# A change to a kernel

A Trainium2 kernel in raw Bass. Each change is traced through the code before it is run; then its result is given, and at the end why.

## The inputs

From the reference program:

~~~python
D_MODEL = 1024
BATCH = 1
SEQ = 512
DEPTH = 1
CHUNK = 64
Q_BLOCK = 128
SB_WIDTH = D_MODEL // 2
SB_HEAD_DIM = 64
SB_HEADS = SB_WIDTH // SB_HEAD_DIM
ML_WIDTH = D_MODEL - SB_WIDTH
ML_HEADS = 4
ML_HEAD_DIM = ML_WIDTH // ML_HEADS
MIX_WIDTH = SB_WIDTH + ML_WIDTH
CONV_WIDTH = 4
IN_SIZES = (SB_WIDTH, SB_WIDTH, SB_WIDTH, 2 * ML_WIDTH, ML_WIDTH, ML_WIDTH, ML_HEADS, ML_HEADS)
IN_WIDTH = 3 * SB_WIDTH + 4 * ML_WIDTH + 2 * ML_HEADS
PEER_HEADS = 8
PEER_NKEYS = 128
PEER_EXPERTS = PEER_NKEYS * PEER_NKEYS
PEER_TOPK = 16
PEER_QDIM = 256
PEER_HALF = PEER_QDIM // 2
PEER_TOKEN_BLOCK = 128
N_MOD = 6
EPS = 1e-6
DEPTH_2 = 2
N_META = 16
EPS_2 = 1e-5
N_A_LAYERS = DEPTH_2 // 2
N_B_LAYERS = DEPTH_2 - N_A_LAYERS
DIFF_HEAD_DIM = 64
DIFF_HEADS = D_MODEL // (2 * DIFF_HEAD_DIM)
DIFF_V_DIM = 2 * DIFF_HEAD_DIM
ROPE_THETA = 500000.0
ROT_DIM = DIFF_HEAD_DIM // 4
MLA_HEADS = D_MODEL // 64
MLA_NOPE = 64
MLA_ROPE = 32
MLA_V = 64
Q_LORA = 3 * D_MODEL // 8
CONV_W = 3
def setup_inputs(seed=0):
    out = dict(first_inputs(seed))
    for name, value in second_inputs(seed + 1).items():
        if name != "x":
            out[name + "_2"] = value
    return out
def setup_inputs(seed=0):
    import zlib
    import numpy as np
    out = dict(_drawn_inputs(seed))
    spreads = {}
    factors = {'g_norm1': 3.521,
     'b_igate': 64.0,
     'g_q_sb': 5.896,
     'g_k_sb': 5.667,
     'g_out_sb': 3.327,
     'g_out_ml': 4.29,
     'a_lambda_q1_2': 8.0,
     'a_sub_norm_2': 3.963,
     'kv_norm_2': 8.0,
     'kv_a_norm_2': 8.0,
     'b_attn_norm_2': 8.0,
     'b_q_a_norm_2': 8.0,
     'ffn_norm_2': 3.373,
     'ffn_conv_b_2': 8.0,
     'final_norm_2': 8.071}
    for name, (base, spread) in spreads.items():
        noise = np.random.default_rng([zlib.crc32(name.encode()), seed]).standard_normal(out[name].shape)
        drawn = base * np.exp(spread * noise) if base else spread * noise
        out[name] = __import__('jax').numpy.asarray(drawn.astype(out[name].dtype))
    for name, factor in factors.items():
        out[name] = (out[name] * factor).astype(out[name].dtype)
    return out
~~~

## The kernel

This version passes the check below. Parts that the changes do not touch are left out, as marked.

~~~python
from contextlib import ExitStack
import math
import numpy as np
import concourse.bass as bass
from concourse import mybir
F32 = mybir.dt.float32
F32R = mybir.dt.float32r
U32 = mybir.dt.uint32
BF16 = mybir.dt.bfloat16
ALU = mybir.AluOpType
ACT = mybir.ActivationFunctionType
AX = mybir.AxisListType.X
P = 128
D = 1024
DC = D // P
# ... lines 16 to 33 left out
KR_ROPE = 3 * QK_TILES + 3
# ... lines 35 to 37 left out
ROPE_STEPS = 2 + PER_ROPE
# ... lines 39 to 42 left out
D_FF = 2816
FC = D_FF // P
CONV2 = 3
CHUNK = 64
EPS1, EPS2 = 1e-6, 1e-5
LAM_INIT = 0.8 - 0.6 * math.exp(-0.3 * 0)
BIG = 1e30
LOWEST = -3.0e38
SLOT = 1024
RING = 4
STAGES = [("qk_sb", 2), ("v_sb", 1), ("qk_ml", 2), ("v_ml", 1),
          ("o_ml", 1),
          ("w_out", 2), ("peer_q", 4), ("experts_u", 16), ("experts", 48), ("v_diff", 2), ("qk_diff", 4), ("o_diff", 2),
          ("ffn0", 12), ("mla", 4), ("o_mla", 2), ("ffn1", 12)]
TURN = {}
_t = 0
for _n, _k in STAGES:
    TURN[_n] = _t
    _t += _k
TURNS = _t
FFN_PARTS = (6, 6, 6, 4)
FFN_FIRST = (0, 6, 12, 18)
LIVE = 12
HALVES = 2 * RING
PASS_UNITS = 12
PRODUCTS = ("A11", "A22", "S1", "A12", "S2", "S4", "S3")
SUMS = ("S3", "S1", "S2", "S4")
KEPT = ("A11", "S1", "S2", "S3")
def ffn_units():
# ... lines 72 to 78 stand in the diff
        units += [("S4", f), ("S3", f)]
        for _ in range(behind):
            units.append(("out", out))
            out += 1
    units.append(("A22", FC - 1))
    for o in range(out, DC * FC // 4):
        units.append(("out", o))
    return units
FFN_UNITS = ffn_units()
NUNITS = len(FFN_UNITS)
UNIT = {u: m for m, u in enumerate(FFN_UNITS)}
OUT_SLOTS = DC * FC // 8
TAIL_SLOT = 3 * PASS_UNITS // 2
RING_SLOTS = 2 * FC + OUT_SLOTS - TAIL_SLOT
ADDS = len(FFN_PARTS) * DC
LATER = NUNITS - RING_SLOTS
VEC = {}
VECS = [("b_ada", 6 * DC), ("g_norm1", DC), ("conv_w", DC * CONV1), ("g_q_sb", 1), ("g_k_sb", 1),
        ("g_out_sb", 4), ("g_out_ml", 4), ("g_norm2", DC), ("b_igate", 1), ("b_fgate", 1),
        ("w_gates", DC * 36), ("a_attn_norm", DC), ("lambdas", 4), ("a_sub_norm", 1), ("kv_norm", DC),
        ("kv_a_norm", KVC), ("b_attn_norm", DC), ("b_q_a_norm", QC), ("ffn_norm", 2 * DC),
        ("ffn_conv_w", 2 * FC * CONV2), ("ffn_conv_b", 2 * FC), ("final_norm", DC), ("eps", 2)]
NVEC = 0
for _n, _k in VECS:
    VEC[_n] = NVEC
    NVEC += _k
# ... lines 105 to 129 left out
class Norm:
# ... lines 131 to 135 left out
    def __init__(self, groups, tokens, bank=None, merged=None):
# ... lines 137 to 148 left out
        self.rooted = Norm.groups
# ... lines 150 to 159 left out
def build(nc, c_d, ada_d, stream, ffn_out_d, consts_d, vecs_d, tables_d, x_d, keys_d, u_rows, v_rows, chunks_d, act_d, gates_d, out_d):
    with ExitStack() as ctx:
# ... lines 162 to 209 left out
        def col(name, i=0, rows=P):
            return vec[0:rows, VEC[name] + i:VEC[name] + i + 1]
# ... lines 212 to 359 left out
        def part_of(f):
            return next(p for p in reversed(range(len(FFN_PARTS))) if f >= FFN_FIRST[p])
        def gated_at(f):
            p = part_of(f)
            return p % 2 * (LIVE // 2) + f - FFN_FIRST[p]
        def half_of(w, m):
            return w[:, m % HALVES // 2, m % 2 * BANK:(m % 2 + 1) * BANK]
        def out_block(o, i):
            p = o // PASS_UNITS
            n = 4 * (o - p * PASS_UNITS) + i
            return p, n // FFN_PARTS[p], n % FFN_PARTS[p]
        def out_unit(p, t):
            n = FFN_PARTS[p]
            return UNIT["out", p * PASS_UNITS + (t * n + n - 1) // 4]
        def outs_within(first, end):
            return [(p, t) for p in range(len(FFN_PARTS)) for t in range(DC) if first <= out_unit(p, t) < end]
# ... lines 376 to 385 left out
        def raw_half(k, m):
            kind, i = FFN_UNITS[m]
            if kind in ("S2", "S4"):
                return s_sum[k][kind == "S4"]
            if kind == "S3":
                return s_sum[k][2 + i % 2]
            if kind == "S1":
                return ring[:, (2 * i + 1) % RING, 0:BANK]
            if kind == "out":
                q = i // 2
                src = out_raw[k][out_buffer(q)] if q < TAIL_SLOT else ring[:, (2 * FC + q - TAIL_SLOT) % RING, :]
                return src[:, i % 2 * BANK:(i % 2 + 1) * BANK]
            s = (2 * i + (kind == "A22")) % RING
            return ring[:, s, BANK:] if kind in ("A12", "A22") else ring[:, s, 0:BANK]
# ... lines 400 to 407 left out
        def sb_seen(g, s):
            qs = [q for q in SB_QUERIES[g] if q >= s]
            first = SB_SLOTS[g].index((s, qs[0]))
            step = qs[1] - qs[0] if len(qs) == 2 else 1
            return first, len(qs), slice(qs[0], qs[-1] + 1, step)
# ... lines 413 to 439 left out
        slot_used = sem("slot_used")
# ... lines 441 to 449 left out
        rstd_ready = sem("rstd_ready")
# ... lines 451 to 542 left out
        silu_high = sem("silu_high")
# ... lines 544 to 548 left out
        joined = sem("joined")
# ... lines 550 to 582 left out
        s_lat = Split(n_lat)
# ... lines 584 to 598 left out
        def wait(eng, s, value):
            if not isinstance(value, int) or value > 0:
                eng.wait_ge(s, value)
        def turns(eng, n, body):
# ... lines 603 to 605 left out
            elif n > 2:
# ... lines 607 to 610 left out
        def norm_sums(pe, n, lhsT, only=None):
# ... lines 612 to 632 left out
        def norm_root(act, n, g, scale, eps):
# ... lines 634 to 637 left out
            act.activation(r if n.T == SEQ else split(r), ms_psum(n, gi), ACT.Ln,
                           bias=col("eps", eps), scale=scale).then_inc(ln_done, 1)
            act.wait_ge(ln_done, gi + 1)
            act.activation(r, r, ACT.Exp, scale=-0.5).then_inc(rstd_ready, 1)
# ... lines 642 to 646 left out
        def merged_add(dve, n, k):
            total = sq_sums[0 if n is n_diff else 1]
            dve.wait_ge(sq_ready, n.q0 + k + 1)
            if k > 1:
                dve.wait_ge(sq_added, n.a0 + k - 1)
            other = total if k > 1 else sq2[:, (n.q0 + k - 1) % 2, :]
            dve.tensor_tensor(total, sq2[:, (n.q0 + k) % 2, :], other, ALU.add).then_inc(sq_added, 1)
# ... lines 654 to 662 left out
        def scaled_low(dve, sp, c, gain, high=h_hi, low=h_lo):
            dve.wait_ge(h_hi_ready, sp.q0 + c + 1)
            dve.scalar_tensor_tensor(low[:, c, :], x[:, c, :], gain, high[:, c, :], ALU.mult, ALU.subtract)\
                .then_inc(h_split, 1)
        def norm_rstd(act, n, src, scale, eps, ready=None, behind=None):
            k = 0
            for g in range(len(n.chunks) + 1):
# ... lines 670 to 673 left out
                if g:
                    norm_root(act, n, g - 1, scale, eps)
                    if behind is not None:
                        behind(g - 1)
        def exp_log(act):
            act.preload_act_table_set("natural_log_exp_and_others")
        def norm_apply(dve, n, src, gain, dst, only=None):
            for g, group in enumerate(n.chunks):
# ... lines 682 to 684 left out
                dve.wait_ge(rstd_ready, gi + 1)
# ... lines 686 to 689 left out
        def split_normed(dve, sp, src, gain, shift=None):
# ... lines 691 to 693 left out
            dve.wait_ge(rstd_ready, gi + 1)
# ... lines 695 to 747 left out
        def span(eng, lo, hi, body):
# ... lines 749 to 753 left out
            elif hi > lo:
# ... lines 755 to 767 left out
                eng.wait_ge(slot_used, used(MLA_TURN, ROPE_SLOT + t // 2))
            else:
                eng.wait_ge(head_made, 6 + t // 2 + 1)
        def value_made(eng, i):
            if i % 5 == 4:
                eng.wait_ge(slot_used, used(MLA_TURN, V_SLOT + i // 5))
            else:
                eng.wait_ge(head_made, 8 + 4 * (i // 5) + i % 5 + 1)
        def query_made(eng, pr):
            if pr % 2:
                eng.wait_ge(slot_used, used(MLA_TURN, Q_SLOT + pr // 2))
            else:
                eng.wait_ge(head_made, 16 + pr // 2 + 1)
        def query_pair(pr):
            return (3 + pr) % 4
        def value_rows(i):
            b = i % 5
            return (0, META) if b == 0 else (META + (b - 1) * P, META + b * P)
        def unit0(k):
            return TURN[f"ffn{k}"] * RING + k * LATER
        def y_count(k, c):
            return k * 3 * (DC // 2) + 3 * (c // 2) + c % 2 + 1
        def t_count(k, j, i):
            return k * 5 * (DC // 2) + 5 * j + i + 1
        def ring_loads(k, j):
            return 16 * (TURN[f"ffn{k}"] + j // RING + 1)
        def out_loads(k, q):
            first = (15, 3)[out_buffer(q)] * k
            return 16 * (first + (q + 1 if q < PASS_UNITS else 13 + (q - PASS_UNITS) // 2 if q % 2 == 0 else (q - 13) // 2 + 1))
        def s_count(k, kind, f):
            return k * len(SUMS) * FC + len(SUMS) * f + SUMS.index(kind) + 1
        def raw_loaded(eng, k, m):
            kind, i = FFN_UNITS[m]
            if kind in SUMS:
                eng.wait_ge(s_added, s_count(k, kind, i))
            elif kind == "out" and i // 2 < TAIL_SLOT:
                eng.wait_ge(out_in[out_buffer(i // 2)], out_loads(k, i // 2))
            else:
                j = 2 * FC + i // 2 - TAIL_SLOT if kind == "out" else 2 * i + (kind == "A22")
                eng.wait_ge(slot_loaded[j % RING], ring_loads(k, j))
        block = ctx.enter_context(nc.Block())
        @block.sync
        def _(sp):
            for s in range(RING):
                if s == 2:
                    sp.dma_start(const[:, 0:P], consts_d[:, 0:P]).then_inc(x_in, 16)
                    sp.dma_start(vec[:, :], vecs_d).then_inc(const_in, 16)
                    sp.wait_ge(ada_in[3], 16)
                sp.dma_start(ring[:, s, :], stream[s]).then_inc(slot_loaded[s], 16)
            def load_turns(first, end):
                with sp.Fori(first, end) as i:
                    for s in range(RING):
                        sp.wait_ge(lo_ready, i * RING + (s + 1 - RING + ahead(first)))
                        sp.dma_start(ring[:, s, :], stream[bass.ds(i * RING + s, 1), :, :]
                                     .rearrange("o p n -> (o p) n")).then_inc(slot_loaded[s], 16)
            def released(j):
                if j >= 2 * FC:
                    return UNIT["out", 2 * (TAIL_SLOT + j - 2 * FC) + 1] + 1
                return UNIT[("A12", "A22")[j % 2], j // 2] + 1
            def load_ring(k, j):
                if j < RING:
                    sp.wait_ge(lo_ready, used(ffn_behind(k), j))
                else:
                    sp.wait_ge(lo_ready, unit0(k) + released(j - RING))
                    if j < 2 * FC + RING:
                        sp.wait_ge(s_added, s_count(k, "S4", (j - RING) // 2))
                sp.dma_start(ring[:, j % RING, :], stream[TURN[f"ffn{k}"] * RING + j]).then_inc(slot_loaded[j % RING], 16)
            def load_out(k, q):
                if q == 0:
                    sp.wait_ge(slot_used, used(ffn_behind(k), RING - 1))
                elif q == PASS_UNITS + 1:
                    sp.wait_ge(slot_used, unit0(k) + UNIT["out", 2 * PASS_UNITS - 1] + 1)
                else:
                    before = q - 1 if q <= PASS_UNITS else q - 2
                    sp.wait_ge(lo_ready, unit0(k) + UNIT["out", 2 * before + 1] + 1)
                sp.dma_start(out_raw[k][out_buffer(q)], ffn_out_d[k * TAIL_SLOT + q])\
                    .then_inc(out_in[out_buffer(q)], 16)
            def load_ffn(k):
                taken = 0
                load_ring(k, 0)
                for f in range(FC):
                    load_ring(k, 2 * f + 1)
                    load_ring(k, 2 * f + 2)
                    while taken < TAIL_SLOT and UNIT["out", 2 * taken] < UNIT["S3", f] + 2:
                        load_out(k, taken)
                        taken += 1
                for q in range(taken, TAIL_SLOT):
                    load_out(k, q)
                for j in range(2 * FC + 1, RING_SLOTS):
# ... lines 857 to 859 left out
            for s in range(RING):
                sp.wait_ge(lo_ready, unit0(0) + released(2 * FC + s))
# ... lines 862 to 865 left out
        def _(pe):
# ... lines 867 to 875 left out
            def tile1(name, turn, s, bank, between=None):
                split_wait(pe, name, turn, s)
                for c in range(DC):
# ... lines 879 to 881 left out
                    if between is not None:
                        between(c)
            def first_tiles(name, sp, part, between=None):
                for s in range(2):
                    split_wait(pe, name, TURN[name], s)
                for c in range(DC):
# ... lines 888 to 892 left out
                    if between is not None:
                        between(c)
# ... lines 895 to 999 left out
            for h in range(SB_HEADS):
# ... lines 1001 to 1013 left out
                elif h <= ML_HEADS:
# ... lines 1015 to 1020 left out
                elif h % 2:
# ... lines 1022 to 1037 left out
            for h in range(ML_HEADS):
# ... lines 1039 to 1044 left out
                elif h >= 2:
# ... lines 1046 to 1102 left out
            def tile_u(name, turn, s, bank, between=None):
                split_wait(pe, name, turn, s)
                for c in range(DC):
# ... lines 1106 to 1108 left out
                    if between is not None:
                        between(c)
            def early_tile(j, s, between=None):
                wait(pe, gelu_done, j * RING + (s - 1))
                tile_u("experts_u", j + TURN["experts_u"], s, 4 + s % 2, between=between)
# ... lines 1114 to 1178 left out
            for c in range(DC):
                for b in range(TB):
                    if b:
                        pe.wait_ge(y_kept, 2 * b)
                    elif T_BANKS[c] not in (4, 5):
# ... lines 1184 to 1194 left out
            def tile2(name, turn, s, pair, src=(h_hi, h_lo), spans=((0, HALF), (HALF, L)), between=None):
                split_wait(pe, name, turn, s)
                for c in range(DC):
                    if between and c == 3:
                        between()
# ... lines 1200 to 1217 left out
            def project(t):
                if t == 0:
                    pe.wait_ge(v_taken, 4)
                elif t == 1:
                    pe.wait_ge(v_taken, 10)
                elif t == 2:
# ... lines 1224 to 1226 left out
                tile2("qk_diff", TURN["qk_diff"] + t // RING, t % RING, qk_tile(t)[1],
                      between=(lambda: rotate(t - 1)) if t in (1, 2) else None)
# ... lines 1229 to 1235 left out
            def values(half):
                for s in range(RING):
# ... lines 1238 to 1255 left out
                    if half == 0 and s == 2:
                        pe.wait_ge(rstd_ready, n_diff.rooted)
# ... lines 1258 to 1346 left out
            for u in range(n + 3):
# ... lines 1348 to 1351 left out
                elif h == D_LAST and b == 1:
# ... lines 1353 to 1371 left out
            def ffn(k, n, sp):
                halves = FFN_HALVES[k]
                width = halves[0][1] - halves[0][0]
                U0, C0, F0 = unit0(k), k * len(KEPT) * FC, k * FC
# ... lines 1376 to 1387 left out
                    pe.wait_ge(h_split, sp.q0 + 2 * j + 1)
                def odd(j):
                    pe.wait_ge(h_split, sp.q0 + 2 * j + 2)
                def mixed_halves(j):
                    pe.wait_ge(t_made, t_count(k, j, 4))
                def combined(i):
                    return lambda j: (t_hi[k][j][:, i, 0:width], t_lo[k][j][:, i, 0:width])
                def out_part(m, o):
                    w = half_of(w_hi, m), half_of(w_lo, m)
                    for i in range(4):
                        p, t, j = out_block(o, i)
                        f = FFN_FIRST[p] + j
                        if t == 0:
                            pe.wait_ge(gated_split, F0 + f + 1)
                        if j == 0:
                            if p == 0 and t < 2:
                                pe.wait_ge(ln_done, n.rooted)
                                pe.wait_ge(o_added, k * DC + DC)
                            else:
                                pe.wait_ge(ffn_added, added(k, p, t) - 2)
                        g = gated_hi[k][gated_at(f)], gated_lo[k][gated_at(f)]
                        for q, (u, v) in enumerate(three(g, (w[0][:, i * P:(i + 1) * P], w[1][:, i * P:(i + 1) * P]))):
                            for b, (lo, hi) in enumerate(((META, L),) if k else halves):
                                last = pe.matmul(ps[:, 2 * (t % 2) + b, 0:hi - lo], u, v[:, lo:hi], start=j == 0 and q == 0,
                                                 stop=j == FFN_PARTS[p] - 1 and q == 2)
                    last.then_inc(slot_used, 1)
                for m, (kind, f) in enumerate(FFN_UNITS):
                    pe.wait_ge(lo_ready, U0 + m + 1)
                    if kind == "A11":
                        wait(pe, joined, 5 * F0 + 5 * f - 5)
                        product(m, bank_a(f), lambda j: tokens(2 * j, 0), even, True, False)
                    elif kind == "S1":
                        wait(pe, joined, 5 * F0 + 5 * f - 3)
                        product(m, BANK_C, lambda j: tokens(2 * j, 1), even, True, False)
                    elif kind == "A12":
                        wait(pe, joined, 5 * F0 + 5 * f - 4)
                        product(m, BANK_B, lambda j: tokens(2 * j + 1, 0), odd, True, True)
                    elif kind == "S2":
                        pe.wait_ge(p_kept, C0 + 4 * f + 1)
                        product(m, bank_a(f), combined(1), mixed_halves, False, False)
                    elif kind == "S4":
                        pe.wait_ge(p_kept, C0 + 4 * f + 2)
                        product(m, BANK_C, lambda j: tokens(2 * j + 1, 1), odd, False, True)
                    elif kind == "S3":
                        pe.wait_ge(p_kept, C0 + 4 * f + 3)
                        product(m, bank_a(f), combined(0), mixed_halves, False, False)
                    elif kind == "A22":
                        pe.wait_ge(p_kept, C0 + 4 * f + 4)
                        product(m, bank_a(f), combined(2), mixed_halves, False, True)
                    else:
                        out_part(m, f)
                    if m == UNIT["S2", 0]:
                        merged_sum(pe, n)
            ffn(0, n_ffn0, s_ffn0)
            def latent_sum(c):
                if c == 5:
                    pe.wait_ge(ffn_added, ADDS)
                    merged_sum(pe, n_lat)
            def latent_slot(k):
                split_wait(pe, "mla", MLA_TURN + k // RING, k % RING)
            first_tiles("mla", s_lat, lambda s, c, pair: part2(s, c, 2 + pair), latent_sum)
            tile2("mla", MLA_TURN, 2, 0)
            pe.wait_ge(h_split, s_hq.done)
            pe.wait_ge(lat_taken, 1)
            tile2("mla", MLA_TURN, 3, 2, (hq_hi, hq_lo))
            pe.wait_ge(ln_done, n_lat.rooted)
# ... lines 1454 to 1464 left out
            for pr in range(HEAD_PAIRS):
                if pr == 0:
                    pe.wait_ge(rope_step, 3 * QK_TILES + 2)
                elif pr == 1:
                    pe.wait_ge(ln_done, n_ckv.rooted)
                elif pr == 2:
                    pe.wait_ge(lat_taken, 6)
                elif pr == 3:
                    pe.wait_ge(ln_done, n_cq.rooted)
# ... lines 1474 to 1510 left out
            for pr in range(HEAD_PAIRS):
                if pr == 0:
                    pe.wait_ge(vm_taken, 8)
                elif pr in (1, 2):
                    pe.wait_ge(rope_step, KR_ROPE + ROPE_STEPS * (pr + 1) + 2)
                elif pr == 3:
# ... lines 1517 to 1587 left out
        def _(act):
# ... lines 1589 to 1617 left out
            act.activation(i_row, ps[0:4, 4, :], ACT.Identity, bias=col("b_igate", 0, 4)).then_inc(gates_taken, 1)
# ... lines 1619 to 1624 left out
            for name, n in (("qk_sb", 8), ("v_sb", 4), ("qk_ml", 8), ("v_ml", 4), ("o_ml", 4)):
# ... lines 1626 to 1629 left out
                for t in range(n):
# ... lines 1631 to 1637 left out
                    elif name == "qk_ml" and t < TB:
# ... lines 1639 to 1815 left out
            for g in range(groups):
                step, n = g // 4, 2 * g
                if g % 4 == 0:
                    wait(act, g_saved[step % 2], 16 * (step // 2))
                if g + 1 < groups:
                    scale_hot(g + 1)
                for k in (n, n + 1):
                    if k % DC == DC - 1:
                        early_gelu(G_TURN + step // RING, step % RING)
                    act.wait_ge(g_made, k + 1)
                    act.activation(g_stage[step % 2][:, :, BATCH * (k % DC):BATCH * (k % DC + 1)],
                                   ps[:, k % 4, :].rearrange("p (t i) -> p i t", i=NKEYS), ACT.Copy).then_inc(g_kept, 1)
                if g % 4 == 3:
                    act.wait_ge(g_kept, n + 2)
                    act.dma_start(gates_d[:, step, :], g_stage[step % 2].rearrange("p i t -> p (i t)"))\
                        .then_inc(g_saved[step % 2], 16)
# ... lines 1832 to 1900 left out
            for c in range(DC):
                scaled_high(act, s_diff, c, col("a_attn_norm", c), (y_added, c + 1))
# ... lines 1903 to 1906 left out
            def v_copy(dst, half, done, taken, banks, scales=None):
                act.wait_ge(slot_used, done)
                for b in range(5):
                    r = META if b == 0 else P
                    to, src = dst[0:r, b, half * BANK:(half + 1) * BANK], ps[0:r, banks(b), :]
                    if scales is None:
                        act.activation(to, src, ACT.Copy).then_inc(taken, 1)
                    else:
                        act.activation(to, src, ACT.Identity, scale=scales[0:r, b:b + 1]).then_inc(taken, 1)
# ... lines 1916 to 1992 left out
            def out_chunks(name, k, n, sp):
                (lo1, hi1), (lo2, hi2) = FFN_HALVES[k]
                width = hi1 - lo1
                def chunk(c):
# ... lines 1997 to 2001 left out
                    act.activation(y, x[:, c, lo1:hi2], ACT.Identity, scale=col("ffn_norm", DC * k + c)).then_inc(tokens_made, 1)
                    act.wait_ge(tokens_made, y_count(k, c))
                    if c % 2 == 0:
                        act.activation(h_hi[:, c, lo1:hi1], y[:, 0:width], ACT.Copy)
                        act.wait_ge(t_made, t_count(k, j, 0))
                        act.activation(h_hi[:, c, lo2:hi2], ffn_t1[:, 0:width], ACT.Copy).then_inc(h_hi_ready, 1)
                    else:
                        act.activation(h_hi[:, c, lo1:hi2], y, ACT.Copy).then_inc(h_hi_ready, 1)
                        act.wait_ge(t_made, t_count(k, j, 3))
                        act.activation(t_hi[k][j][:, :, 0:width], ffn_w[:, :, 0:width], ACT.Copy).then_inc(tokens_made, 1)
                    merged_square(act, n, c, (o_added, k * DC + c + 1))
                for t in range(DC):
                    if t:
                        chunk(t - 1)
                    if t < RING:
                        split_next(act, name, 0, t)
                    elif t < DC - 1:
                        half_high(k, 2 * (t - RING))
                        half_high(k, 2 * (t - RING) + 1)
                chunk(DC - 1)
                half_high(k, HALVES - 2)
                half_high(k, HALVES - 1)
            out_chunks("o_diff", 0, n_ffn0, s_ffn0)
            def ffn(k, n, after):
                (lo1, hi1), (lo2, hi2) = FFN_HALVES[k]
                width, first = hi1 - lo1, META if k else 0
                U0, F0 = unit0(k), k * FC
                def keep_product(kind, f):
                    if kind == "A11":
                        wait(act, joined, 5 * F0 + 5 * f - 4)
                    elif kind == "S1":
                        wait(act, joined, 5 * F0 + 5 * f - 2)
                    elif kind == "S2":
                        wait(act, joined, 5 * F0 + 5 * f - 3)
                    else:
                        wait(act, joined, 5 * F0 + 5 * f - 1)
                    bank = BANK_C if kind == "S1" else bank_a(f)
                    act.activation(kept[k][:, KEPT.index(kind), 0:width], ps[:, bank, 0:width], ACT.Copy).then_inc(p_kept, 1)
                def first_tap(f):
                    w = VEC["ffn_conv_w"] + FC * CONV2 * k + CONV2 * f
                    act.wait_ge(a_taken, F0 + f + 1)
                    wait(act, gated_split, F0 + f - 1)
                    act.activation(u_ffn[:, f % 2, first:], a_pad[:, f % 2, first:L], ACT.Identity,
                                   bias=col("ffn_conv_b", FC * k + f), scale=vec[:, w:w + 1]).then_inc(fconv_step, 1)
                def silu(f):
                    u = u_ffn[:, f % 2, first:]
                    act.wait_ge(fconv_step, 4 * F0 + 4 * f + 3)
                    act.activation(u, u, ACT.Silu).then_inc(silu_high, 1)
                def high_gated(f):
                    p = part_of(f)
                    act.wait_ge(joined, 5 * F0 + 5 * f + 5)
                    if p >= 2:
                        act.wait_ge(slot_used, U0 + UNIT["out", (p - 1) * PASS_UNITS - 1] + 1)
                    act.activation(gated_hi[k][gated_at(f)][:, first:], u_ffn[:, f % 2, first:], ACT.Copy)\
                        .then_inc(silu_high, 1)
                def chunk(t):
                    ready = ffn_added, added(k, len(FFN_PARTS) - 1, t)
                    if k == 0:
                        scaled_high(act, s_lat, t, col("kv_norm", t), ready)
                    merged_square(act, after, t, ready)
                last = FC - 1
                taken = 0
                for m, (kind, f) in enumerate(FFN_UNITS):
                    act.wait_ge(slot_used, U0 + m + 1)
                    if kind in KEPT:
                        keep_product(kind, f)
                    if m == UNIT["S2", 0]:
# ... lines 2069 to 2078 stand in the diff
                        half_high(k, m + HALVES)
                    elif k == 0 and m >= NUNITS - 5 and (m - NUNITS) % 2:
# ... lines 2081 to 2087 stand in the diff
                    chunk(t)
                exp_log(act)
            ffn(0, n_ffn0, n_lat)
            act.wait_ge(ffn_added, ADDS)
            act.dma_start(table, tables_d[:, 1, :]).then_inc(tables_in, 16)
            for c in range(DC):
                scaled_high(act, s_hq, c, col("b_attn_norm", c), (ffn_added, ADDS), hq_hi)
            norm_root(act, n_lat, 0, 1.0 / D, 1)
            def next_slots(first, end):
                for k in range(first, end):
                    split_next(act, "mla", k // RING, k % RING)
            def high_latent(n, src, dst, chunks):
                act.wait_ge(normed, n.done)
                for c in range(chunks):
                    act.activation(dst[:, c, :], src[:, c, :], ACT.Copy).then_inc(h_hi_ready, 1)
            next_slots(0, 2)
            act.wait_ge(lat_taken, 2)
            norm_rstd(act, n_ckv, lambda c: ckv[:, c, :], 1.0 / KV_LORA, 1)
            next_slots(2, 4)
            high_latent(n_ckv, ckv, ckv_hi, KVC)
            next_slots(4, 5)
            act.wait_ge(lat_taken, 6)
            norm_rstd(act, n_cq, lambda c: cq[:, c, :], 1.0 / Q_LORA, 1)
            next_slots(5, 6)
            for pr in range(HEAD_PAIRS):
                if pr == 4:
# ... lines 2114 to 2139 left out
            def m_meta(step):
                if step == 0:
                    act.wait_ge(meta_step, DIFF_META_STEPS + 2)
                    act.activation(pmm[0:META, :, :], pmm[0:META, :, :], ACT.Exp, scale=scale).then_inc(meta_act, 1)
                elif step == 1:
# ... lines 2145 to 2147 left out
                elif step == 2:
# ... lines 2149 to 2230 left out
        def _(dve):
# ... lines 2232 to 2272 left out
            def qk_normed(g):
                norm_apply(dve, n_qk, lambda c: qk[:, c, :], lambda c: col("g_q_sb" if c < 4 else "g_k_sb"),
                           lambda c: qk[:, c, :], g)
            for c in range(DC):
                dve.wait_ge(win_taken, 12 + c + 1)
                wait(dve, conv_step, CONV1 * c)
                for j in range(CONV1):
                    src = conv_in[:, c, j:j + SEQ]
                    w = col("conv_w", CONV1 * c + j)
# ... lines 2282 to 2342 left out
            def y_normed(g):
                norm_apply(dve, n_ysb, lambda c: mixed[:, c, :], lambda c: col("g_out_sb", c), lambda c: mixed[:, c, :], g)
# ... lines 2345 to 2381 left out
            def ml_gated(c):
                gi = n_yml.g0 + c
                dve.wait_ge(rstd_ready, gi + 1)
                y = mixed[:, 4 + c, :]
                dve.scalar_tensor_tensor(y, y, col("g_out_ml", c), rstd1[:, gi % 2, :], ALU.mult, ALU.mult)\
# ... lines 2387 to 2430 left out
            def after(back=1):
                dve.wait_ge(route, steps[0] - (back - 1))
            grid = [P, PEER_HEADS, TOPK, TOPK]
            def finish_gates(b):
# ... lines 2435 to 2437 left out
                after()
                end(dve.reciprocal(sums[:, 1, :], sums[:, 0, :]))
                after()
# ... lines 2441 to 2444 left out
            def route_block(b):
# ... lines 2446 to 2451 left out
                after()
# ... lines 2453 to 2455 left out
                after()
# ... lines 2457 to 2459 left out
                after()
# ... lines 2461 to 2463 left out
                after()
# ... lines 2465 to 2467 left out
                after()
# ... lines 2469 to 2476 left out
                after()
# ... lines 2478 to 2480 left out
                after()
# ... lines 2482 to 2484 left out
                after()
# ... lines 2486 to 2488 left out
                after()
# ... lines 2490 to 2492 left out
                after()
# ... lines 2494 to 2496 left out
                after()
                end(dve.tensor_copy(gate_sum[b % 2][:, 0, :], top[:, :, 0]))
                after()
# ... lines 2500 to 2504 left out
                after()
# ... lines 2506 to 2510 left out
                for t in range(2):
                    after()
# ... lines 2513 to 2515 left out
                    after()
                    end(dve.tensor_tensor(onehot, onehot, halves[:, :, t, :].unsqueeze(2).broadcast_to(grid),
                                          ALU.mult))
                    after()
                    last = dve.tensor_reduce(to[:, t, :], flat, AX, ALU.add)
                    end(last)
                if b == 0:
                    after()
# ... lines 2524 to 2561 left out
            def take_rows(count):
                for _ in range(count):
# ... lines 2564 to 2577 left out
                    elif s == 0:
# ... lines 2579 to 2639 left out
            def diff_low(c):
                scaled_low(dve, s_diff, c, col("a_attn_norm", c))
# ... lines 2642 to 2645 left out
            for c in range(5, DC):
                y_add(c)
                merged_add(dve, n_diff, c - 4)
            for c in range(2, DC):
                diff_low(c)
                if c + 2 < DC:
                    merged_add(dve, n_diff, c + 2)
# ... lines 2653 to 2656 left out
            def rope(dst, raw, rotated, tmp, cos, sin, step, step0):
                dve.tensor_tensor(dst, raw, cos, ALU.mult).then_inc(step, 1)
                dve.tensor_tensor(split(tmp), rotated, split(sin), ALU.mult).then_inc(step, 1)
                rope_sum(dst, tmp, step, step0)
            def rope_sum(dst, tmp, step, step0):
                dve.wait_ge(step, step0 + 2)
                dve.tensor_tensor(dst, dst, tmp, ALU.add).then_inc(step, 1)
            dve.wait_ge(tables_in, 16)
            dve.wait_ge(rstd_ready, n_diff.rooted)
# ... lines 2666 to 2757 left out
            for c in range(8):
                gi = n_sub.g0 + c
                dve.wait_ge(rstd_ready, gi + 1)
# ... lines 2761 to 2763 left out
                dve.scalar_tensor_tensor(o_d[:, c, :], o_d[:, c, :], col("a_sub_norm"), r, ALU.mult, ALU.mult)\
# ... lines 2765 to 2768 left out
            def weight_sums(k, f):
                a, s1, (s2, s4) = ring[:, 2 * f % RING, :], raw_half(k, UNIT["S1", f]), s_sum[k][0:2]
                dve.wait_ge(slot_loaded[2 * f % RING], ring_loads(k, 2 * f))
                dve.wait_ge(slot_loaded[(2 * f + 1) % RING], ring_loads(k, 2 * f + 1))
                dve.tensor_tensor(raw_half(k, UNIT["S3", f]), a[:, 0:BANK], s1, ALU.add).then_inc(s_added, 1)
                dve.tensor_tensor(s1, s1, raw_half(k, UNIT["A22", f]), ALU.add).then_inc(s_added, 1)
                dve.wait_ge(s_added, s_count(k, "S1", f))
# ... lines 2776 to 2778 left out
            def out_add(name, k, n, sp):
# ... lines 2780 to 2801 left out
                    dve.tensor_tensor(h_lo[:, c, lo1:hi2], y[:, 1], h_hi[:, c, lo1:hi2], ALU.subtract).then_inc(h_split, 1)
                    dve.wait_ge(tokens_made, y_count(k, 2 * j + 1) + 1)
                    dve.wait_ge(t_made, t_count(k, j, 3))
                    dve.tensor_tensor(t_lo[k][j][:, :, 0:width], w, t_hi[k][j][:, :, 0:width], ALU.subtract).then_inc(t_made, 1)
                for t in range(DC):
                    dve.wait_ge(slot_used, used(TURN[name], t))
                    dve.tensor_tensor(split(x[:, t, :]), split(x[:, t, :]), pair(t % 2), ALU.add).then_inc(o_added, 1)
                    (odd_chunk if t % 2 else even_chunk)(t)
                    if t:
                        merged_add(dve, n, t)
                    if t == 3:
                        weight_sums(k, 0)
            def ffn(k, n, after):
                (lo1, hi1), (lo2, hi2) = FFN_HALVES[k]
                width, first = hi1 - lo1, META if k else 0
                U0, C0, F0 = unit0(k), k * len(KEPT) * FC, k * FC
                c1, c4, c2, c3 = (kept[k][:, i, 0:width] for i in range(4))
                def join_a(f, half):
                    dst = a_pad[:, f % 2, CONV2 - 1:]
                    if half == 0:
                        dve.wait_ge(slot_used, U0 + UNIT["A12", f] + 1)
                        dve.wait_ge(p_kept, C0 + 4 * f + 1)
                        dve.tensor_tensor(dst[:, lo1:hi1], ps[:, BANK_B, 0:width], c1, ALU.add).then_inc(joined, 1)
                    else:
                        dve.wait_ge(slot_used, U0 + UNIT["S4", f] + 1)
                        dve.wait_ge(p_kept, C0 + 4 * f + 3)
                        dve.tensor_tensor(dst[:, lo2:hi2], ps[:, BANK_C, 0:width], c2, ALU.add).then_inc(joined, 1)
# ... lines 2829 to 2834 stand in the diff
                    for j in range(1, CONV2):
                        w = VEC["ffn_conv_w"] + FC * CONV2 * k + CONV2 * f + j
                        dve.wait_ge(fconv_step, 4 * F0 + 4 * f + j)
                        dve.scalar_tensor_tensor(u, a[:, j:j + L - first], vec[:, w:w + 1], u, ALU.mult, ALU.add)\
                            .then_inc(fconv_step, 1)
                def join_b(f):
                    dve.wait_ge(p_kept, C0 + 4 * f + 4)
                    dve.tensor_tensor(c3, c3, c4, ALU.add).then_inc(joined, 1)
                def gate(f):
                    u = u_ffn[:, f % 2, :]
                    dve.wait_ge(silu_high, 2 * F0 + 2 * f + 1)
                    dve.tensor_tensor(u[:, first:], u[:, first:], r_tok[:, first:], ALU.mult).then_inc(fconv_step, 1)
                    dve.wait_ge(fconv_step, 4 * F0 + 4 * f + 4)
                    dve.wait_ge(joined, 5 * F0 + 5 * f + 3)
                    dve.scalar_tensor_tensor(u[:, lo2:hi2], c3, -1.0, u[:, lo2:hi2], ALU.mult, ALU.mult).then_inc(joined, 1)
                    dve.wait_ge(slot_used, U0 + UNIT["A22", f] + 1)
                    start = max(first, lo1)
                    dve.scalar_tensor_tensor(u[:, start:hi1], ps[:, bank_a(f), start - lo1:width], -1.0, u[:, start:hi1],
                                             ALU.mult, ALU.mult).then_inc(joined, 1)
                def low_gated(f):
                    dve.wait_ge(silu_high, 2 * F0 + 2 * f + 2)
                    i = gated_at(f)
                    dve.tensor_tensor(gated_lo[k][i][:, first:], u_ffn[:, f % 2, first:], gated_hi[k][i][:, first:], ALU.subtract)\
                        .then_inc(gated_split, 1)
                def add_out(p, t):
                    dve.wait_ge(slot_used, U0 + out_unit(p, t) + 1)
# ... lines 2861 to 2872 stand in the diff
                for m, (kind, f) in enumerate(FFN_UNITS):
                    if kind == "A12":
                        join_a(f, 0)
                    elif kind == "S4":
                        join_a(f, 1)
                        norm_a(f)
# ... lines 2879 to 2889 stand in the diff
                            weight_sums(k, FFN_UNITS[m + HALVES][1] + 1)
# ... lines 2891 to 2902 stand in the diff
                dve.wait_ge(slot_used, used(MLA_TURN, k))
                dst = ckv[:, k, :] if k < 2 else kr_raw if k == 2 else cq[:, k - 3, :]
                banks = (2, 3, 0, 2, 3, 2)[k]
                dve.tensor_tensor(split(dst), pair(banks), split(r_tok), ALU.mult).then_inc(lat_taken, 1)
            def low_latent(sp, src, parts, chunks):
                for c in range(chunks):
                    low_part(dve, sp, c, src[:, c, :], 0, parts=parts)
            for c in range(DC):
                scaled_low(dve, s_hq, c, col("b_attn_norm", c), hq_hi, hq_lo)
            dve.wait_ge(rstd_ready, n_lat.rooted)
            for k in range(4):
                lat_take(k)
            norm_apply(dve, n_ckv, lambda c: ckv[:, c, :], lambda c: col("kv_a_norm", c), lambda c: ckv[:, c, :])
            low_latent(s_ckv, ckv, (ckv_hi, ckv_lo), KVC)
            lat_take(4)
            dve.wait_ge(tables_in, 32)
            dve.tensor_tensor(kr, kr_raw, tab("cos"), ALU.mult).then_inc(rope_step, 1)
            dve.wait_ge(rot_ready, QK_TILES + 1)
            dve.wait_ge(rope_step, 3 * QK_TILES + 1)
            dve.tensor_tensor(split(kr_raw), pair(0), split(tab("sin")), ALU.mult).then_inc(rope_step, 1)
            dve.wait_ge(rope_step, 3 * QK_TILES + 2)
            dve.tensor_tensor(kr, kr, kr_raw, ALU.add).then_inc(rope_step, 1)
            lat_take(5)
            norm_apply(dve, n_cq, lambda c: cq[:, c, :], lambda c: col("b_q_a_norm", c), lambda c: cq[:, c, :])
            def odd_half(dst, pr, banks):
                dve.tensor_copy(split(dst[NOPE:P, 2 * pr + 1, :]), ps[NOPE:P, 2 * banks:2 * banks + 2, 0:HALF])\
# ... lines 2929 to 2937 left out
            def query_rope(t):
                step = KR_ROPE + ROPE_STEPS * t
                raw, tmp = raw_m[:, t, :], tmp_m[:, t % 2, :]
                dve.wait_ge(rot_ready, QK_TILES + 1 + t + 1)
                if t >= 2:
                    dve.wait_ge(rope_step, step - ROPE_STEPS)
                dve.tensor_tensor(split(tmp), pair(t % 2), split(tab("sin")), ALU.mult).then_inc(rope_step, 1)
                dve.tensor_tensor(raw, raw, tab("cos"), ALU.mult).then_inc(rope_step, 1)
                dve.wait_ge(rope_step, step + 2)
# ... lines 2947 to 2994 left out
            dve.wait_ge(rstd_ready, n_fin.rooted)
            for c in range(DC):
                last = dve.scalar_tensor_tensor(y_out[:, c, :], x[:, c, :], col("final_norm", c),
# ... lines 2998 to 3011 left out
def kernel(**inp):
# ... lines 3013 to 3024 left out
    def ffn_slots(k):
        w = feature_slots(a["ffn_w_in_2"][k])
        w = w.reshape(2 * FC, P, DC // 2, 2, P).transpose(0, 1, 3, 2, 4).reshape(2, FC, P, SLOT)
        up = w.transpose(1, 0, 2, 3).reshape(2 * FC, P, SLOT)
        down = a["ffn_w_out_2"][k].reshape(FC, P, DC, P)
        blocks = [down[f, :, t] for p, n in enumerate(FFN_PARTS) for t in range(DC) for f in range(FFN_FIRST[p], FFN_FIRST[p] + n)]
# ... lines 3031 to 3058 left out
    for name, key in (("b_ada", "b_ada"), ("g_norm1", "g_norm1"), ("g_out_sb", "g_out_sb"),
                      ("g_out_ml", "g_out_ml"), ("g_norm2", "g_norm2"), ("a_attn_norm", "a_attn_norm_2"),
                      ("a_sub_norm", "a_sub_norm_2"), ("kv_norm", "kv_norm_2"), ("kv_a_norm", "kv_a_norm_2"),
# ... lines 3062 to 3065 left out
    put("ffn_conv_w", a["ffn_conv_w_2"].reshape(2, CONV2, FC, P).transpose(3, 0, 2, 1).reshape(P, 2 * FC * CONV2))
# ... lines 3067 to 3138 left out
~~~

## The check

Each version is built for the chip and then run in the instruction-level simulator with its race detector on. The run must end, and the outputs must be finite and agree with the reference within bounds. A version can fail by a data race, a semaphore race, a deadlock, NaN or inf, wrong values, a read of memory that it has not written, or a refusal by the build. The simulator fills memory that was never written with NaN and refuses most reads of bytes that still belong to an earlier tile.

## Change 1, to the kernel above

~~~diff
--- before.py
+++ after.py
@@ -72,7 +72,7 @@
     units, out = [], 0
     for f in range(FC):
         units += [("A11", f)] + ([("A22", f - 1)] if f else []) + [("S1", f), ("A12", f), ("S2", f)]
-        between, behind = (0, 0) if f < 6 else (1, 1) if f < 18 else (2, 1) if f < FC - 1 else (0, 1)
+        between, behind = (0, 0) if f < 6 else (0, 2) if f in FFN_FIRST else (1, 1) if f < 18 else (2, 1) if f < FC - 1 else (1, 1)
         for _ in range(between):
             units.append(("out", out))
             out += 1
@@ -2069,10 +2069,12 @@
                         norm_root(act, n, 0, 1.0 / D, 1)
                     if kind == "S3":
                         first_tap(f)
-                    elif kind == "A22":
-                        silu(f)
-                    elif kind == "A12" and f:
+                    elif kind == "S1" and f:
+                        silu(f - 1)
+                    elif kind == "S4" and f:
                         high_gated(f - 1)
+                    elif m == UNIT["A22", last]:
+                        silu(last)
                     elif m == UNIT["A22", last] + 1:
                         high_gated(last)
                     if m + HALVES < NUNITS:
@@ -2081,7 +2083,7 @@
                         split_slot(act, MLA_TURN, (m + 5 - NUNITS) // 2)
                         if m == NUNITS - 1:
                             split_slot(act, MLA_TURN, RING - 1)
-                    while taken < DC - 2 and m > UNIT["A22", last] and out_unit(3, taken + 1) <= m:
+                    while taken < DC - 2 and m > UNIT["A22", last] and out_unit(3, taken) <= m:
                         chunk(taken)
                         taken += 1
                 for t in range(taken, DC):
@@ -2829,6 +2831,8 @@
                 def norm_a(f):
                     a = a_pad[:, f % 2, CONV2 - 1 + lo1:CONV2 - 1 + hi2]
                     dve.wait_ge(joined, 5 * F0 + 5 * f + 2)
+                    if f == 0:
+                        dve.wait_ge(rstd_ready, n.rooted)
                     dve.tensor_tensor(a, a, r_tok[:, lo1:hi2], ALU.mult).then_inc(a_taken, 1)
                 def taps(f):
                     u, a = u_ffn[:, f % 2, first:], a_pad[:, f % 2, first:]
@@ -2861,12 +2865,16 @@
                     wait(dve, ffn_added, added(k, p, t) - DC if p else 0)
                     to = out_tokens(k, x[:, t, :])
                     dve.tensor_tensor(to, to, out_banks(k, p, t), ALU.add).then_inc(ffn_added, 1)
+                def last_chunk(t):
+                    if k == 0:
+                        scaled_low(dve, s_lat, t, col("kv_norm", t))
+                    if t:
+                        merged_add(dve, after, t)
                 def half_low(m):
                     dve.wait_ge(hi_ready, U0 + m + 1)
                     dve.tensor_tensor(half_of(w_lo, m), raw_half(k, m), half_of(w_hi, m), ALU.subtract).then_inc(lo_ready, 1)
                 dve.wait_ge(lo_ready, U0 + HALVES)
                 weight_sums(k, 1)
-                dve.wait_ge(rstd_ready, n.rooted)
                 if k == 0:
                     dve.memset(a_pad[:, :, 0:CONV2 - 1], 0.0).then_inc(pads_zeroed, 1)
                     dve.wait_ge(pads_zeroed, PADS + 1)
@@ -2879,11 +2887,8 @@
                     elif kind == "out":
                         for p, t in outs_within(m, m + 1):
                             add_out(p, t)
-                            if p == len(FFN_PARTS) - 1:
-                                if k == 0:
-                                    scaled_low(dve, s_lat, t, col("kv_norm", t))
-                                if t:
-                                    merged_add(dve, after, t)
+                            if p == len(FFN_PARTS) - 1 and t:
+                                last_chunk(t - 1)
                     if m + HALVES < NUNITS:
                         half_low(m + HALVES)
                         if FFN_UNITS[m + HALVES][0] == "S3" and FFN_UNITS[m + HALVES][1] + 1 < FC:
@@ -2891,12 +2896,15 @@
                     if kind == "S3":
                         taps(f)
                         join_b(f)
-                    elif kind == "A22":
-                        gate(f)
                     elif kind == "A12" and f:
+                        gate(f - 1)
+                    elif kind == "S4" and f:
                         low_gated(f - 1)
+                    elif m == UNIT["A22", FC - 1]:
+                        gate(FC - 1)
                     elif m == UNIT["A22", FC - 1] + 1:
                         low_gated(FC - 1)
+                last_chunk(DC - 1)
             out_add("o_diff", 0, n_ffn0, s_ffn0)
             ffn(0, n_ffn0, n_lat)
             def lat_take(k):
~~~

### Trace

1. The diff, hunk by hunk.
 - `ffn_units`: for f=6, 12, 18 the (between, behind) pair becomes (0, 2), and for f=21 it becomes (1, 1). Unit order only.
 - ACT loop: `silu(f-1)` moves to unit S1 f, and `high_gated(f-1)` moves to S4 f. The last silu stays at the last A22. Buffers are `u_ffn` and `gated_hi`; semaphores are `silu_high`, `joined`.
 - ACT `chunk(taken)` is gated by `out_unit(3, taken)` rather than `taken + 1`.
 - DVE: the `rstd_ready` wait moves from before the loop into `norm_a(0)`.
 - DVE: new `last_chunk(t)`, called one t later, with a final `last_chunk(DC - 1)`.
 - DVE loop: `gate(f-1)` moves from A22 f-1 to A12 f, and `low_gated(f-1)` moves to S4 f. Semaphores `joined`, `fconv_step`, `gated_split`; PSUM bank `bank_a`.

2. Unit totals. Before: f=6..17 gives 24 outs, f=18..20 gives 9, f=21 gives 1, total 34. After: f=6..17 gives 24, f=18 gives 2, f=19 and 20 give 6, f=21 gives 2, total 34. The remaining 10 of 44 follow the last A22. Slot counts are unchanged.

3. Does PE wait for gated blocks that come too late? Out 1 needs `gated_split` for f=5. It now stands after S3 6, while `low_gated(5)` runs at the DVE step S4 6, which needs only `slot_used` through S4 6. Outs 12 and 13 stand after S3 12, with `low_gated(11)` at S4 12. Outs 24 and 25 stand after S3 18, with `low_gated(17)` at S4 18. Out 36 needs f=21, whose `low_gated(21)` runs at the step of out 34. No cycle arises there.

4. Does the moved `rstd_ready` wait hold? The first use of `r_tok` in this phase is in `norm_a(0)`, and `norm_root` runs on ACT at S2 0, before S4 0. `gate` also reads `r_tok`, always later on DVE. That closes.

5. The `silu_high` chain. ACT issues silu(f-1) at S1 f and high_gated(f-1) at S4 f, giving 2(f-1)+1 and 2(f-1)+2 in order. `gate` waits for the first and `low_gated` for the second. The `silu` wait of `fconv_step` 4(f-1)+3 is met by `taps(f-1)` at S3 f-1. `first_tap(f)` waits `a_taken` f+1, which is `norm_a(f)`, later on DVE than gate(f-1). The `fconv_step` numbering therefore stays intact.

6. The `joined` numbering. It has five increments per f: `join_a(f, 0)`, `join_a(f, 1)`, `join_b(f)`, and two in `gate(f)`. The old order put gate(f-1) at A22 f-1, and the unit list is `("A11", f)`, `("A22", f - 1)`, `("S1", f)`, `("A12", f)`. So gate(f-1) came before join_a(f, 0), and gate's increments were 5(f-1)+4 and 5(f-1)+5.
 In the new loop at m = A12 f, `if kind == "A12": join_a(f, 0)` comes first, then half_low, then `gate(f - 1)`. For F0=0 the sequence becomes: join_a(0,0)=1, join_a(0,1)=2, join_b(0)=3, join_a(1,0)=4, gate(0) first=5, gate(0) second=6, join_a(1,1)=7, join_b(1)=8, join_a(2,0)=9, gate(1)=10 and 11. Thus the second increment of gate(f-1) moves from 5f to 5f+1. No printed waiter was renumbered.

7. First consumer: `high_gated(f-1)` waits `joined, 5*F0 + 5*(f-1) + 5`, that is 5f. For f=1 it waits for 5, reached when the first gate multiplication, on `u[:, lo2:hi2]`, completes. The second one writes `u[:, start:hi1]` and gives 6. ACT then reads all of `u_ffn[:, 0, first:]`. Is that closed elsewhere? ACT's other waits there are `slot_used` of S4 1 (PE) and, for p >= 2, an out unit. PE's S4 1 waits `p_kept` 4·1+2 and `lo_ready`, whose half_low ran at a DVE step eight units earlier, before gate(0). Neither follows gate(0)'s second write. The read and the write lie on different engines with no edge between them. The same holds for f=2, which waits 10 against 11, and for the middle ones such as f=12, waiting 60 against 61.

8. Last trip. gate(21) runs at the last A22 with no join_a(22, 0) before it, so its increments are 109 and 110 and `high_gated(21)`, waiting for 110, is sound. Only f-1 = 0..20 are exposed.

9. Second consumer: PE at A11 f waits `joined` 5f-5. For f=2 that is 5, formerly gate(0)'s second multiplication, which reads `ps[:, bank_a(0), ...]`. It is now the first. The second PSUM read carries 6. The line defining `bank_a` is left out, but A11 f is issued before A22 f-1, both into `bank_a`, so two banks must alternate, and A11 2 reopens the bank of f=0. Does `lo_ready` close it? A11 2 lies 7 units after A11 1, so its low half is made at S3 0, before gate(0) at A12 1. It does not. The Trainium skill's PSUM page says two engines on one bank and quadrant at once is a collision that hardware does not arbitrate, so this is a second unordered pair.

10. Other `joined` waiters. keep S3 waits 5f-1, which is now join_a(f, 0) and not the gate's read of c3. ACT has already passed high_gated(f-1) with 5f at S4 f, so gate's first read of c3 is done. That one closes. keep A11 (5f-4), keep S2 (5f-3) and keep S1 (5f-2) come no earlier than their readers: join_a(f-1,0), join_a(f-1,1) and join_b(f-1). PE A12 and S1 close alike.

11. Could it be a semaphore race? All `joined` increments come from one engine in its queue order, so the values are well defined; only their meaning shifted. The tail `last_chunk` calls cover t=0..7 once, in order: t-1 at each t from 1 to 7, and then 7. The earlier ACT `chunk` still waits for its own `ffn_added`.

12. Weighing. No deadlock or build refusal appears. The misnumbered `joined` leaves gate's second multiplication unordered against ACT's `high_gated` copy of `u_ffn`, and against PE's A11 write of the same bank. The first missing edge is met at f=1, on every schedule. Wrong values could follow, but the race detector should stop the run earlier. The forecast is a data race.

Verdict before the run: it fails with a data race (chance of passing: 4 in 100).

### Result

The version failed with a data race.

~~~text
RaceCondition: Single-core race (core 0)
READ(arena_64) without proper synchronization with prior op WRITE(arena_64) which is DVE instruction #2115, but this READ is only synchronized with DVE instructions through #2114.
Prior Instruction I-27615 : DVE TensorScalarPtr wait:S[slot_used]>=348 out=[dt.float32@arena_64_set+1060:[[25776, 128], [1, 264]]] in=[dt.float32@ps_set+2048:[[4096, 128], [1, 264]], -1, dt.float32@arena_64_set+1060:[[25776, 128], [1, 264]]] op0=AluOpType.mult reverse0=False op1=AluOpType.mult reverse1=False apply_transpose=False is_tensor_scalar_addr=False is_scalar_tensor_tensor=True is_tensor_tensor_scan=False negate_second_output=False  update:S[joined]++1
Current Instruction I-19446 : ACT Activation wait:S[joined]>=5 out=[dt.float32r@arena_r_65_set+2120:[[25776, 128], [1, 528]]] in=[dt.float32@arena_64_set+1060:[[25776, 128], [1, 528]], 0, 1, 0] func=ActivationFunctionType.Copy  update:S[silu_high]++1
~~~

## Trying a fix

Step 7 found it: ACT's wait `joined>=5` is `high_gated(0)`, and DVE #2115 is `gate(0)`'s second multiplication, numbered 6 behind `join_a(1, 0)`. Calling `gate(f - 1)` before `join_a(f, 0)` restores 5f for both that reader and step 9's PE wait, where renumbering needs two lines.

~~~diff
--- before.py
+++ after.py
@@ -2881,4 +2881,6 @@
                 for m, (kind, f) in enumerate(FFN_UNITS):
                     if kind == "A12":
+                        if f:
+                            gate(f - 1)
                         join_a(f, 0)
                     elif kind == "S4":
@@ -2897,6 +2899,4 @@
                         taps(f)
                         join_b(f)
-                    elif kind == "A12" and f:
-                        gate(f - 1)
                     elif kind == "S4" and f:
                         low_gated(f - 1)
~~~

Gate(f-1) again gives 5f-1 and 5f, and join_a(f, 0) gives 5f+1, so every printed wait has its old meaning. Gate now precedes a half_low, but its silu runs at S1 f, whose low half was made eight units earlier: no cycle appears. The remaining risk is a second fault from the new unit order or the later `rstd_ready` wait, where left-out lines and arena sharing matter. A pass is likely. Chance of passing: 82 in 100.

The patched version passed the check.

The pass confirms that the copy and the multiplication are ordered again; the patched version was not run on a chip. The patch cures the fault. It gives up a part of the change: `gate(f - 1)` stays at A12 but no longer runs behind `join_a(f, 0)` and the `half_low` of that unit. The same move mends the PE wait of step 9, which no run tested alone. Renumbering the two waits would also have had to except `high_gated(21)`: its last `joined` increment stays 110 in phase 0, as step 8 found, so a wait for 111 there would not be met in that phase.

## Why change 1 failed

A wait for a count covers only the increments numbered up to it, so a wait written for one order of increments has to be proved again in another; some still hold, as step 10 shows. This follows from the code's own counting. Before the change, `gate(f - 1)` ran at unit A22 f-1, ahead of `join_a(f, 0)`, and its last increment was 5f. After the change it was 5f+1, while `high_gated(f - 1)` still waited for 5f.

The Trainium skill's architecture overview says engines run in parallel and unsynchronized access to one memory is a real hazard. A chip could therefore copy up to 264 columns before their final multiplication; not run.

The trace in hindsight. The forecast before the run was right, and steps 6 and 7 decided it. Step 9's second pair is not named by the message. The "second PSUM read" of that step is the only one in `gate`: the multiplication before it reads `c3` in SBUF. The pair follows from the printed counts, but rests on the left-out `bank_a` definition for the alternation of banks; it was not run alone. The patched version does not have it, since the second increment of `gate(f - 1)` is 5f again, the number for which A11 f+1 waits. The pass also shows that the new unit order, the later `silu` and `low_gated` steps and the moved `rstd_ready` wait hold in the check, since the patched version keeps them all.

To carry over. When a change moves increments of a shared counting semaphore past others on the same engine, write out the new sequence and recheck each waiter's number, including the first and last trip where the sequence differs.
